# A change to a kernel

A Trainium2 kernel in raw Bass for eight cores. Each change is traced through the code before it is run; then its result is given, and at the end why.

## The inputs

From the reference program:

~~~python
D_MODEL = 1024
BATCH = 8
SEQ = 2048
DEPTH = 1
DEC_BATCH = 128
DEC_SEQ = 8
PAST_LEN = 8192
WINDOW = 128
A_HEADS = 8
A_KV_HEADS = 2
A_HEAD_DIM = 64
A_GROUP = A_HEADS // A_KV_HEADS
B_HEADS = 4
B_KEY_DIM = 128
B_VAL_DIM = 128
CONV_W = 4
DN_CHUNK = 64
CONV_DIM = B_HEADS * (2 * B_KEY_DIM + B_VAL_DIM)
D_FF = 2816
EPS = 1e-6
IN_SIZES = (A_HEADS * A_HEAD_DIM, A_KV_HEADS * A_HEAD_DIM, A_KV_HEADS * A_HEAD_DIM,
            CONV_DIM, B_HEADS * B_VAL_DIM, B_HEADS, B_HEADS, D_MODEL, D_MODEL)
IN_DIM = sum(IN_SIZES)
def setup_inputs(seed: int = 0) -> dict:
    key = jax.random.key(seed)
    ks = iter(jax.random.split(key, 32))
    def nrm(shape, scale=1.0):
        return scale * jax.random.normal(next(ks), shape, jnp.float32)
    def gain(n):
        return 1.0 + 0.02 * nrm((DEPTH, n))
    win_buf = min(WINDOW, PAST_LEN)
    dt = jnp.exp(jax.random.uniform(next(ks), (DEPTH, B_HEADS), jnp.float32, math.log(1e-3), math.log(1e-1)))
    return {
        'x_prompt': nrm((BATCH, SEQ, D_MODEL)),
        'x_sample': nrm((DEC_BATCH, DEC_SEQ, D_MODEL)),
        'cache_swa_k': nrm((DEPTH, DEC_BATCH, win_buf, A_KV_HEADS, A_HEAD_DIM)),
        'cache_swa_v': nrm((DEPTH, DEC_BATCH, win_buf, A_KV_HEADS, A_HEAD_DIM)),
        'state_conv': nrm((DEPTH, DEC_BATCH, CONV_W - 1, CONV_DIM)),
        'state_delta': nrm((DEPTH, DEC_BATCH, B_HEADS, B_KEY_DIM, B_VAL_DIM), 0.1),
        'ffn1_norm_pre': gain(D_MODEL),
        'ffn1_norm_post': gain(D_MODEL),
        'ffn1_w_up': nrm((DEPTH, D_MODEL, 2 * D_FF), D_MODEL ** -0.5),
        'ffn1_w_down': nrm((DEPTH, D_FF, D_MODEL), D_FF ** -0.5),
        'mix_norm_pre': gain(D_MODEL),
        'mix_norm_post': gain(D_MODEL),
        'w_in': nrm((DEPTH, D_MODEL, IN_DIM), D_MODEL ** -0.5),
        'attn_sinks': nrm((DEPTH, A_HEADS)),
        'conv_w': nrm((DEPTH, CONV_W, CONV_DIM), CONV_W ** -0.5),
        'dn_a_log': jnp.log(jax.random.uniform(next(ks), (DEPTH, B_HEADS), jnp.float32, 1.0, 16.0)),
        'dn_dt_bias': jnp.log(jnp.expm1(dt)),
        'dn_out_norm': gain(B_VAL_DIM),
        'w_branch_a': nrm((DEPTH, A_HEADS * A_HEAD_DIM, D_MODEL), (A_HEADS * A_HEAD_DIM) ** -0.5),
        'w_branch_b': nrm((DEPTH, B_HEADS * B_VAL_DIM, D_MODEL), (B_HEADS * B_VAL_DIM) ** -0.5),
        'w_out': nrm((DEPTH, D_MODEL, D_MODEL), D_MODEL ** -0.5),
        'ffn2_norm_pre': gain(D_MODEL),
        'ffn2_norm_post': gain(D_MODEL),
        'ffn2_w_up': nrm((DEPTH, D_MODEL, 2 * D_FF), D_MODEL ** -0.5),
        'ffn2_w_down': nrm((DEPTH, D_FF, D_MODEL), D_FF ** -0.5),
    }
~~~

## The kernel

This version passes the check below. Parts that the changes do not touch are left out, as marked.

~~~python
import numpy as np
import concourse.bass as bass
import concourse.mybir as mybir
from concourse.bass_utils import run_bass_kernel_spmd
F32 = mybir.dt.float32
BF16 = mybir.dt.bfloat16
AF = mybir.ActivationFunctionType
ALU = mybir.AluOpType
AX = mybir.AxisListType
D = 1024
DFF = 2816
NCORE = 8
EPS = 1e-6
NEG = -1e30
CF_NAMES = ['ident', 'ones', 'U_p', 'SL_p', 'U_s', 'SL_s']
CB_NAMES = ['ident', 'ones', 'negid', 'alpha', 'MB_p', 'm_prev', 'm_cur', 'm_prev0', 'm_cur0']
CS_NAMES = ['MB_s', 'BM', 'ms00', 'ms01', 'ms10', 'ms11', 'ms20', 'ms21', 'ms30', 'ms31']
CF = {n: i for i, n in enumerate(CF_NAMES)}
CB = {n: i for i, n in enumerate(CB_NAMES)}
CS = {n: i for i, n in enumerate(CS_NAMES)}
# ... lines 21 to 31 left out
    def by(self, *key):
        assert self.counted.get(key, self.value + self.step) == self.value + self.step, key
        self.value += self.step
        self.counted[key] = self.value
        return self.sem, self.step
    def at(self, *key):
        assert key in self.counted or not self.all_counted, (self.sem.name, key)
        return self.sem, self.counted.get(key, self.step)
# ... lines 40 to 45 left out
    def wait_ge(self, sem, value):
        if self.known.get(sem.name, 0) < value:
            self.known[sem.name] = value
            self.e.wait_ge(sem, value)
# ... lines 50 to 52 left out
        self.at = at
# ... lines 54 to 62 left out
def make_consts():
# ... lines 64 to 73 left out
    cf = np.stack([np.asarray(c[n], np.float32) for n in CF_NAMES], axis=1)
# ... lines 75 to 96 left out
    return [np.ascontiguousarray(a) for a in (cf, cb, cs)]
# ... lines 98 to 105 left out
def bank(k, b, n=512):
# ... lines 107 to 111 left out
def C(k, n):
    return k.cf[:, CF[n], :]
# ... lines 114 to 119 left out
def declare(nc, counted):
    k = Shared()
    k.nc, k.sig = nc, {}
# ... lines 123 to 127 left out
    k.cache_k, k.cache_v = din('cache_k', [16, 128, 128]), din('cache_v', [16, 128, 128])
    k.st_conv, k.st_delta = din('st_conv', [48, 1536]), din('st_delta', [16, 4, 128, 128])
    k.cf_d, k.cb_d = din('cf_in', [128, len(CF_NAMES), 128]), din('cb_in', [128, len(CB_NAMES), 128])
    k.cs_d = din('cs_in', [128, len(CS_NAMES), 128])
# ... lines 132 to 134 left out
    k.w_down = [din('w_down1', [128, 22, D]), din('w_down2', [128, 22, D])]
# ... lines 136 to 140 left out
    k.nk_s, k.nv_s = dout('nk_s', [16, 128, 128]), dout('nv_s', [16, 128, 128])
# ... lines 142 to 150 left out
    k.cf, k.cb = r.put('cf', [len(CF_NAMES), 128], F32), r.put('cb', [len(CB_NAMES), 128], BF16)
# ... lines 152 to 156 left out
    k.wup, k.wdn = r.put('wup', [22, 2, 8, 128], BF16), r.put('wdn', [22, D], BF16)
# ... lines 158 to 191 left out
    k.S, k.tmpS = r.put('S', [4, 128], F32), r.put('tmpS', [4, 128], F32)
# ... lines 193 to 212 left out
    k.nmax, k.rden, k.Obf = r.put('nmax', [8], F32), r.put('rden', [8], F32), r.put('Obf', [512], BF16)
    k.oast = r.put('oast', [2, 4, 128], BF16)
    k.obst = r.put('obst', [2, 4, 128], BF16)
    k.cvout, k.kvout = r.put('cvout', [1536], F32), r.put('kvout', [256], F32)
    last = r.at
    r = Region(nc, sam, W + 135168)
    k.cvd, k.qr, k.rdS = r.put('cvd', [16, 2, 128], BF16), r.put('qr', [4, 128], BF16), r.put('rdS', [512], F32)
    r = Region(nc, last, end)
    k.ck, k.kcT, k.vdup = r.put('ck', [16, 128], BF16), r.put('kcT', [16, 128], BF16), r.put('vdup', [2, 128], BF16)
    r = Region(nc, last, end)
    k.qz = r.put('qz', [16, 128], BF16)
    r = Region(nc, sam, W + 135168)
    k.scraw = r.put('scraw', [1536], F32)
    r = Region(nc, sam, W + 135168)
    k.Sst, k.Ssb = r.put('Sst', [16, 128], F32), r.put('Ssb', [16, 128], BF16)
    r = Region(nc, last, end)
    k.Zk, k.kdm = r.put('Zk', [16 * 136], BF16), r.put('kdm', [16, 128], BF16)
    r = Region(nc, W, pend)
    k.wgate, k.wbr = r.put('wgate', [16, 8, 128], BF16), r.put('wbr', [16, 4, 128], BF16)
    k.wo = r.put('wo', [8, D], BF16)
    r = Region(nc, W + 90112, W + 135168)
    k.hC = [r.put('hC%d' % i, [4, 8, 128], BF16) for i in range(2)]
    k.oaC = [r.put('oaC%d' % i, [4, 4, 128], BF16) for i in range(2)]
    k.obC = [r.put('obC%d' % i, [4, 4, 128], BF16) for i in range(2)]
    r = Region(nc, fence, end)
    k.mT = [r.put('mT%d' % i, [8, 512], BF16) for i in range(2)]
    k.sga = [r.put('sga%d' % i, [512], F32) for i in range(2)]
    k.sgb = [r.put('sgb%d' % i, [512], F32) for i in range(2)]
# ... lines 241 to 247 stand in the diff
        for i in range(2):
            sig('%s%d' % (name, i), 16)
    for j in range(11):
        sig('wup_in%d' % j, 16)
    for j in range(4):
        sig('wdn_in%d' % j, 16)
        sig('wfm_in%d' % j, 16)
        sig('wmrg_in%d' % j, 16)
    for name in (
            'small_exp', 'sq', 'root', 'sg', 'ssq2', 'pe_free', 'stc', 'silu', 'l2ln', 'rn', 'soft_a', 'd2s', 'eg', 'kdsc', 'nt',
            'pt', 'xs', 'sbf', 'osq', 'oln', 'orn', 'p_exp', 'ptA', 'oa', 'kct', 'sgate',
            'negA', 'sinks', 'recip', 'hb', 'hT', 'actT', 'r_sum', 'post', 'soft_v', 'spec', 'sct', 'conv_s', 'conv', 'kqv', 'nn',
            'qkd', 'kdec', 'pw', 'yw', 'vnew', 'tmps', 's_new', 'oz', 'nmax', 'ptD', 'rden', 'onorm', 'oaS', 'mm', 'state',
            'zero', 'x_add', 'hist_in', 'hist_out', 'sqb', 'ug', 'd2b', 'd2i', 'y0', 'qd', 'kde', 'sqq', 'ob', 'kz', 'vz', 'qz',
            'cvz', 'ssb', 'zk', 'kdm', 'mT',
            'tr', 'g_mm', 'u_mm', 'out_mm', 'dense', 'sct_tr', 'l2_mm', 'dec_mm', 'gq', 'dn_tr', 'lvl_mm', 'scan_mm', 'att_mm',
            'gate_mm'):
        sig(name)
    return k
def weave(*lists):
    out = [((i + 0.5) / len(x), n, v) for n, x in enumerate(lists) for i, v in enumerate(x)]
    return [v for _, _, v in sorted(out, key=lambda y: y[:2])]
def next_tiles(groups, gi, i):
    if gi + 1 >= len(groups):
        return []
    n, m = len(groups[gi]), len(groups[gi + 1])
    base = sum(len(g) for g in groups[:gi + 1])
    return [base + j for j in range(m) if j * n // m == i]
def first(groups, gi):
    return sum(len(g) for g in groups[:gi])
def proj_units(gi):
# ... lines 279 to 284 left out
    for i, t in enumerate(MIX_GROUPS[gi]):
# ... lines 286 to 291 left out
def mixer_plan():
    plan = proj_units(0)
    plan.insert(6, ('mtr',))
    sample = ['dec', 'ck', 'kkt', 'a0', 'ntr', 'b0', 'l1', 'c0', 'l2', 'a1', 'l3', 'b1', 'l4', 'c1', 'l5', 'l6', 'yl', 'ss0', 'ss1', 'ss2',
# ... lines 296 to 298 left out
    for gi in range(2, 5):
# ... lines 300 to 325 left out
    gi = 0 if d == 0 else 1 + (d - 1) // 4
# ... lines 327 to 336 left out
def pe_norm_transposes(q, k, w, places):
    S = k.sig
    for j, n in enumerate(places):
        q.wait_ge(*S['hb'].at(w, n))
        if j == 0 and n > 0:
            q.wait_ge(*S['hT'].at(w, n - 1))
        if j >= 2:
            q.wait_ge(*S['hT'].at(w, places[j - 2]))
        pe_transpose(q, k, w, n, j % 2, k.hb[:, n % 2, :])
def up_order(w, gi):
    return (list(range(16, 22)) + list(range(16))) if w == 2 and gi == 0 else list(range(22))
def pe_ffn(q, k, w):
    e, S = q.e, k.sig
    for gi, tiles in enumerate(FFN_GROUPS):
# ... lines 351 to 353 left out
        for i, j in enumerate(up_order(w, gi)):
# ... lines 355 to 367 left out
            x.then_inc(*S['g_mm'].by(w, gi, i))
# ... lines 369 to 375 left out
        for i in range(nt):
# ... lines 377 to 382 left out
            for hh in range(2):
                for j in range(22):
                    if gi == 0 and i == 0 and hh == 0 and j in (0, 6, 12, 17):
                        q.wait_ge(*S['wdn_in%d' % (0, 6, 12, 17).index(j)].at(w))
                    x = e.matmul(bank(k, b + hh), lhsT=k.actT[:, j, i * 128:(i + 1) * 128], rhs=k.wdn[:, j, hh * 512:(hh + 1) * 512],
                                 start=(j == 0), stop=(j == 21))
                x.then_inc(*S['out_mm'].by(w, n, hh))
            pe_norm_transposes(q, k, w, next_tiles(FFN_GROUPS, gi, i))
# ... lines 391 to 397 left out
    S = k.sig
# ... lines 399 to 404 left out
    e, S = q.e, k.sig
    kind, gi, u = p[0], p[1], p[-1]
# ... lines 407 to 413 left out
        e.matmul(bank(k, b, T), lhsT=Cb(k, 'ones'), rhs=k.sqb[:, 0:T], start=True, stop=True).then_inc(*S['dense'].by(u))
# ... lines 415 to 440 left out
def pe_attention(q, k, d, step):
    e, S = q.e, k.sig
    gi, i, sl = where(d)
    g = int(step[1]) if step != 'od' else 0
    rows = slice(g * 64, (g + 1) * 64)
    if step[0] == 'a':
# ... lines 447 to 475 left out
        else:
            q.wait_ge(*S['qz'].at())
            q.wait_ge(*S['cs_in'].at())
# ... lines 479 to 528 left out
def pe_cache_keys(q, k):
    e, S = q.e, k.sig
    q.wait_ge(*S['ck_in'].at())
    for half in range(2):
        for b8 in range(8):
            x = e.transpose(out=bank16(k, 2 + half)[:, hcol(b8)], in_=k.ck[:, half * 8 + b8, :], identity=Cb(k, 'ident'))
        x.then_inc(*S['att_mm'].by('kc', half))
def pe_prep(q, k, d, step):
    e, S = q.e, k.sig
    gi, i, sl = where(d)
    sfx = '_s' if d == 0 else '_p'
    if step == 'dec':
# ... lines 541 to 546 left out
        if d == 0:
            q.wait_ge(*S['cs_in'].at())
        e.matmul(bank(k, 4), lhsT=C(k, 'SL' + sfx), rhs=flat(k.Ug[:, :, :]), start=True, stop=False)
        mb = Cs(k, 'MB_s') if d == 0 else Cb(k, 'MB_p')
        e.matmul(bank(k, 4), lhsT=Cb(k, 'ident'), rhs=heads(mb), start=False, stop=True).then_inc(*S['dec_mm'].by('e', d))
        e.matmul(bank(k, 5), lhsT=C(k, 'ones'), rhs=flat(k.Ug[:, :, :]), start=True, stop=True).then_inc(*S['dec_mm'].by('g', d))
        e.matmul(bank(k, 6, 4), lhsT=C(k, 'SL' + sfx), rhs=k.gcol[sl][:, i, :], start=True, stop=True).then_inc(*S['dec_mm'].by('k', d))
# ... lines 554 to 595 left out
    e, S = q.e, k.sig
# ... lines 597 to 605 left out
    e, S = q.e, k.sig
    gi, i, sl = where(d)
# ... lines 608 to 641 left out
    e, S = q.e, k.sig
    q.wait_ge(*S['oz'].at(d))
    q.wait_ge(*S['sqq'].at(d))
    e.matmul(bank(k, 7), lhsT=Cb(k, 'ones'), rhs=flat(k.osq[:, :, :]), start=True, stop=False)
    e.matmul(bank(k, 7), lhsT=Cb(k, 'alpha'), rhs=flat(k.sqq[:, :, :]), start=False, stop=True).then_inc(*S['scan_mm'].by('n', d))
def pe_scan_sample(q, k, h):
    e, S = q.e, k.sig
# ... lines 649 to 653 left out
    q.wait_ge(*S['ssb'].at(h))
    q.wait_ge(*S['zk'].at(h))
    e.matmul(k.ps[:, 7, hcol(h)], lhsT=k.KQV[0][:, 0, h, 2, :], rhs=Cb(k, 'negid'), start=True, stop=False)
    for b in range(16):
        x = e.matmul(k.ps[:, 7, hcol(h)], lhsT=zk(k, b), rhs=k.Ssb[:, b, :], start=False, stop=(b == 15))
    x.then_inc(*S['scan_mm'].by('x', 0, h))
    q.wait_ge(*S['xs'].at(0, h))
    e.matmul(k.ps[:, 6, hcol(h)], lhsT=k.WT[:, h, :], rhs=k.Xs[:, h, :], start=True, stop=True).then_inc(*S['scan_mm'].by('v', 0, h))
    q.wait_ge(*S['qd'].at(0))
    for b in range(16):
        cols = slice(8 * b, 8 * b + 8)
        e.matmul(k.ps[:, 7, h * 128 + 8 * b:h * 128 + 8 * b + 8], lhsT=k.Ssb[:, b, :], rhs=k.qd[0][:, h, cols],
                 start=(b == 0), stop=False)
    q.wait_ge(*S['vnew'].at(0, h))
    x = e.matmul(k.ps[:, 7, hcol(h)], lhsT=k.vnew[:, h, :], rhs=k.QKd[0][:, h, :], start=False, stop=True)
    x.then_inc(*S['scan_mm'].by('o', 0, h))
    q.wait_ge(*S['kdm'].at(h))
    if h > 0:
        q.wait_ge(*S['state'].at(h - 1))
    for b in range(16):
        x = e.matmul(k.ps[:, 2 + b // 4, hcol(b % 4)], lhsT=k.kdm[:, b, :], rhs=k.vnew[:, h, :], start=True, stop=True)
    x.then_inc(*S['scan_mm'].by('k', 0, h))
def zk(k, b):
    return k.Zk[:, b * 128:(b + 1) * 128]
UNIT = {}
for _p in PLAN:
    if _p[0] in ('pk', 'pq', 'tm', 'conv', 'pz', 'l2', 'spec'):
        UNIT[_p[:-1]] = _p[-1]
# ... lines 682 to 687 stand in the diff
            ch = half * 6 + c6
            x = q.e.transpose(out=k.ps[:, 2 + half, c6 * 48:(c6 + 1) * 48], in_=k.scraw[0:48, hcol(ch)],
                              identity=C(k, 'ident')[0:48, 0:48])
        x.then_inc(*S['sct_tr'].by(half))
    for p in PLAN:
        if p[0] == 'mtr':
            q.wait_ge(*S['post'].at(0, 16))
            pe_mixer_transpose(q, k, 16, 6)
        elif p[0] == 'D':
            step, d = p[1], p[2]
            if step == 'ck':
                q.wait_ge(*S['sct'].at(1))
                pe_cache_keys(q, k)
            elif step in PREP:
                if d == 0 and step == 'dec':
                    q.wait_ge(*S['hT'].at('m', 16))
                pe_prep(q, k, d, step)
            elif step in ATT:
                if d == 0 and step == 'a0':
                    q.wait_ge(*S['kct'].at(1))
                pe_attention(q, k, d, step)
            elif step[:2] == 'ss':
                pe_scan_sample(q, k, int(step[2]))
            elif d == 0:
                if step == 'sn':
                    pe_scan_norm(q, k, 0)
            else:
                pe_scan(q, k, d, step)
        elif p[0] not in ('silu', 'soft'):
            pe_project(q, k, p)
def pe_merge(q, k):
    e, S = q.e, k.sig
    q.wait_ge(*S['oln'].at(16))
    hu = 0
    for gi, tiles in enumerate(MIX_GROUPS):
        nt, sl = len(tiles), gi % 2
        T = nt * 128
        q.wait_ge(*S['hC_in%d' % sl].at(gi))
        for c8 in range(8):
            if gi == 0:
                q.wait_ge(*S['wmrg_in%d' % (c8 // 2)].at(1))
            for half in range(2):
                b = (hu % 3) * 2
                if hu >= 3:
                    q.wait_ge(*S['mm'].at(hu - 3))
                for c in range(8):
                    x = e.matmul(bank(k, b, T), lhsT=k.wgate[:, 2 * c8 + half, c, :], rhs=k.hC[sl][:, 0:nt, c, :],
                                 start=(c == 0), stop=(c == 7))
                x.then_inc(*S['gate_mm'].by('g', hu))
                if c8 == 0:
                    q.wait_ge(*S['oC_in%d' % sl].at(gi, 1))
                src = k.oaC[sl] if half == 0 else k.obC[sl]
                for c in range(4):
                    x = e.matmul(bank(k, b + 1, T), lhsT=k.wbr[:, 2 * c8 + half, c, :], rhs=src[:, 0:nt, c, :],
                                 start=(c == 0), stop=(c == 3))
                x.then_inc(*S['gate_mm'].by('b', hu))
# ... lines 744 to 753 stand in the diff
    q.wait_ge(*S['wo_in'].at())
    q.wait_ge(*S['mT'].at(gi, 7))
    if gi < 4 or i < 2:
        if n > 0:
            q.wait_ge(*S['post'].at(1, n - 1) if gi < 4 or i == 0 else S['mm'].at(79))
    else:
        q.wait_ge(*S['post'].at(1, n - 2))
    for hh in range(2):
        for c in range(8):
            x = e.matmul(bank(k, b + hh), lhsT=k.mT[gi % 2][:, c, i * 128:(i + 1) * 128], rhs=k.wo[:, c, hh * 512:(hh + 1) * 512],
                         start=(c == 0), stop=(c == 7))
        x.then_inc(*S['out_mm'].by(1, n, hh))
def pe_program(e, k):
    q = Engine(e)
    S = k.sig
    q.wait_ge(*S['cb_in'].at())
    q.wait_ge(*S['const_in'].at('last'))
    pe_norm_transposes(q, k, 0, [0, 1, 2, 3])
    pe_ffn(q, k, 0)
    pe_mixer(q, k)
    pe_merge(q, k)
    pe_ffn(q, k, 2)
def act_norm(q, k, w, n):
    e, S = q.e, k.sig
    s = n % 2
    q.wait_ge(*S['Xn_in%d' % s].at(w, n))
    q.wait_ge(*S['sq'].so_far())
    e.activation(out=k.sqj[:, :], in_=k.Xn[:, s, :], func=AF.Square, accum_out=k.ssq[:, s:s + 1]).then_inc(*S['sq'].by(w, n))
    q.wait_ge(*S['sq'].at(w, n))
    if n >= 2:
        q.wait_ge(*S['hb'].at(w, n - 2))
    e.activation(out=k.rstd[:, s:s + 1], in_=k.ssq[:, s:s + 1], func=AF.Sqrt, bias=EPS, scale=1.0 / D).then_inc(*S['root'].by(w, n))
def act_mixer_norm(q, k, n):
    e, S = q.e, k.sig
# ... lines 788 to 796 left out
    e, S = q.e, k.sig
# ... lines 798 to 805 left out
def act_ffn(q, k, w):
    e, S = q.e, k.sig
    for gi, tiles in enumerate(FFN_GROUPS):
        n0, nt = first(FFN_GROUPS, gi), len(tiles)
        T = nt * 128
        for i in range(22):
            q.wait_ge(*S['g_mm'].at(w, gi, i))
# ... lines 813 to 819 left out
        for i in range(nt):
            for m in next_tiles(FFN_GROUPS, gi, i):
                act_norm(q, k, w, m)
# ... lines 823 to 826 left out
    e, S = q.e, k.sig
    kind, gi, u = p[0], p[1], p[-1]
# ... lines 829 to 877 left out
    e, S = q.e, k.sig
# ... lines 879 to 897 left out
    e, S = q.e, k.sig
# ... lines 899 to 908 left out
def act_step(q, k, step, d):
    e, S = q.e, k.sig
    gi, i, sl = where(d)
# ... lines 912 to 967 left out
        q.wait_ge(*S['att_mm'].at('o', d))
        if d >= 2:
            q.wait_ge(*S['oa_out%d' % p].at(d - 2))
        e.copy(out=k.oast[:, p, :, :], in_=bank16(k, 2)[:, 0:512].rearrange("p (c n) -> p c n", n=128)).then_inc(*S['oa'].by(d))
    elif step == 'ck':
        for half in range(2):
            q.wait_ge(*S['att_mm'].at('kc', half))
            e.copy(out=k.kcT[:, half * 8:(half + 1) * 8, :],
                   in_=bank16(k, 2 + half).rearrange("p (b n) -> p b n", n=128)).then_inc(*S['kct'].by(half))
    elif step[:2] == 'ss':
        h = int(step[2])
        q.wait_ge(*S['scan_mm'].at('x', 0, h))
        e.copy(out=k.Xs[:, h, :], in_=k.ps[:, 7, hcol(h)]).then_inc(*S['xs'].by(0, h))
def act_merge(q, k):
    e, S = q.e, k.sig
    hu = 0
    for gi, tiles in enumerate(MIX_GROUPS):
        T = len(tiles) * 128
        for c8 in range(8):
            x = c8 % 2
            if c8 >= 2:
                q.wait_ge(*S['mT'].at(gi, c8 - 2))
            elif gi > 0:
                q.wait_ge(*S['mT'].at(gi - 1, 6 + c8))
            for half in range(2):
                q.wait_ge(*S['gate_mm'].at('g', hu))
                dst = k.sga[x] if half == 0 else k.sgb[x]
                e.activation(out=dst[:, 0:T], in_=bank(k, (hu % 3) * 2, T), func=AF.Sigmoid).then_inc(*S['sgate'].by(hu))
# ... lines 996 to 1008 stand in the diff
    q.wait_ge(*S['const_in'].at('last'))
    e.activation(out=k.negA[:, :], in_=k.smallp[:, 0:4], func=AF.Exp).then_inc(*S['small_exp'].by())
    for n in range(4):
        act_norm(q, k, 0, n)
    act_ffn(q, k, 0)
    for p in PLAN:
        if p[0] == 'mtr':
            act_mixer_norm(q, k, 16)
        elif p[0] == 'D':
            if p[1] == 'dec' and p[2] == 0:
                q.wait_ge(*S['zero'].at())
            act_step(q, k, p[1], p[2])
        elif p[0] == 'silu':
            act_silu(q, k, p[1], p[2])
        elif p[0] == 'soft':
            act_soft(q, k, p[1])
        else:
            act_project(q, k, p)
    act_merge(q, k)
    act_ffn(q, k, 2)
def dve_hb(q, k, w, n):
    e, S = q.e, k.sig
    s = n % 2
    q.wait_ge(*S['root'].at(w, n))
    e.reciprocal(out=k.rstd[:, s:s + 1], in_=k.rstd[:, s:s + 1]).then_inc(*S['recip'].by(w, n))
    q.wait_ge(*S['recip'].at(w, n))
    if n >= 2:
        q.wait_ge(*S['tr'].at(w, n - 2))
    e.tensor_scalar(out=k.hb[:, s, :], in0=k.Xn[:, s, :], scalar1=k.rstd[:, s:s + 1], scalar2=None,
                    op0=ALU.mult).then_inc(*S['hb'].by(w, n))
def dve_evict(q, k, w, n, place, bankno):
    e, S = q.e, k.sig
    q.wait_ge(*S['tr'].at(w, n))
    e.tensor_tensor(out=k.hT[:, :, place * 128:(place + 1) * 128], in0=bank16(k, bankno).rearrange("p (c n) -> p c n", n=128),
                    in1=bc(k.gpreT[:, w, :].unsqueeze(2), [128, 8, 128]), op=ALU.mult).then_inc(*S['hT'].by(w, n))
def dve_mixer_hb(q, k, n):
    e, S = q.e, k.sig
# ... lines 1046 to 1053 left out
    e, S = q.e, k.sig
# ... lines 1055 to 1060 left out
def dve_post(q, k, ph, n, b):
    e, S = q.e, k.sig
    q.wait_ge(*S['ssq2'].at(ph, n, 1))
    q.wait_ge(*S['post'].so_far())
    e.tensor_tensor(out=k.r1[:, :], in0=k.ss2[:, 0:1], in1=k.ss2[:, 1:2], op=ALU.add).then_inc(*S['r_sum'].by(ph, n))
    q.wait_ge(*S['root'].at('p', ph, n))
    e.reciprocal(out=k.r1[:, :], in_=k.r1[:, :]).then_inc(*S['recip'].by('p', ph, n))
    q.wait_ge(*S['recip'].at('p', ph, n))
    q.wait_ge(*S['gpost_in'].at(ph))
    if n > 0:
        q.wait_ge(*S['x_add'].at(ph, n - 1))
    for hh in range(2):
        x = e.scalar_tensor_tensor(out=k.tmp[:, hh * 512:(hh + 1) * 512], in0=bank(k, b + hh), scalar=k.r1[:, 0:1],
                                   in1=k.gpost[:, hh * 512:(hh + 1) * 512], op0=ALU.mult, op1=ALU.mult)
    x.then_inc(*S['post'].by(ph, n))
def dve_ffn(q, k, w):
    e, S = q.e, k.sig
    for gi, tiles in enumerate(FFN_GROUPS):
        n0, nt = first(FFN_GROUPS, gi), len(tiles)
        T = nt * 128
        for i, j in enumerate(up_order(w, gi)):
# ... lines 1082 to 1089 left out
        for i in range(nt):
# ... lines 1091 to 1093 left out
            for m in new[:2]:
                dve_hb(q, k, w, m)
            if w == 0 and i >= 1:
                dve_mixer_hb(q, k, n - 1)
            dve_post(q, k, w, n, 6 if i % 2 == 0 else 4)
            for x, m in enumerate(new):
                dve_evict(q, k, w, m, m - m0, x % 2)
                if x + 2 < len(new):
                    dve_hb(q, k, w, new[x + 2])
# ... lines 1103 to 1105 left out
CONV_NO = {c: i for i, c in enumerate(CONV_ORDER)}
def dve_conv(q, k, p):
    e, S = q.e, k.sig
    gi, ch, u = p[1], p[2], p[3]
# ... lines 1110 to 1129 left out
    e, S = q.e, k.sig
# ... lines 1131 to 1156 left out
def dve_spec(q, k, p):
    e, S = q.e, k.sig
    gi, i, m, u = p[1:]
    q.wait_ge(*S['dense'].at(u))
    if gi > 0:
        q.wait_ge(*S['small_out'].at('sample'))
# ... lines 1163 to 1168 left out
    e, S = q.e, k.sig
# ... lines 1170 to 1175 left out
def dve_step(q, k, step, d):
    e, S = q.e, k.sig
    gi, i, sl = where(d)
# ... lines 1179 to 1240 left out
    elif step[0] == 'c' and step != 'ck':
# ... lines 1242 to 1255 left out
    e, S = q.e, k.sig
# ... lines 1257 to 1263 left out
            q.wait_ge(*S['att_mm'].at('o', d - 1))
        e.tensor_tensor(out=k.Obf[:, g * 256:(g + 1) * 256].rearrange("p (c n) -> p c n", n=64), in0=O[:, :, 0:64],
                        in1=bc(k.rden[:, g * 4:(g + 1) * 4].unsqueeze(2), [128, 4, 64]), op=ALU.mult).then_inc(*S['onorm'].by(d, g))
        return
    if g == 1:
        q.wait_ge(*S['oaS'].at(0))
    e.reciprocal(out=k.rdS[:, :], in_=bank(k, 2)).then_inc(*S['rden'].by(d, g))
    q.wait_ge(*S['rden'].at(d, g))
    for c in range(4):
        h = g * 4 + c
        rows = slice((h % 2) * 64, (h % 2) * 64 + 64)
        x = e.tensor_tensor(out=k.oast[rows, 0, h // 2, :].rearrange("p (b t) -> p b t", t=8),
                            in0=k.ps[rows, 3, :].rearrange("p (b x t) -> p b x t", x=4, t=8)[:, :, c, :],
                            in1=k.rdS[rows, :].rearrange("p (b x t) -> p b x t", x=4, t=8)[:, :, c, :], op=ALU.mult)
    x.then_inc(*S['oaS'].by(g))
def dve_merge(q, k):
    e, S = q.e, k.sig
    hu = 0
    for gi, tiles in enumerate(MIX_GROUPS):
        T = len(tiles) * 128
        for c8 in range(8):
            x = c8 % 2
            for half in range(2):
                q.wait_ge(*S['gate_mm'].at('b', hu))
                q.wait_ge(*S['sgate'].at(hu))
                dst = k.sga[x] if half == 0 else k.sgb[x]
                e.tensor_tensor(out=dst[:, 0:T], in0=bank(k, (hu % 3) * 2 + 1, T), in1=dst[:, 0:T],
                                op=ALU.mult).then_inc(*S['mm'].by(hu))
# ... lines 1292 to 1306 stand in the diff
    q.wait_ge(*S['const_in'].at('last'))
    e.tensor_copy(out=k.shl[:, 0, :], in_=k.smallp[:, 8:16])
    e.tensor_copy(out=k.sks[:, 0, :], in_=k.smallp[:, 20:22]).then_inc(*S['sinks'].by('high'))
    q.wait_ge(*S['sinks'].at('high'))
    e.tensor_tensor(out=k.shl[:, 1, :], in0=k.smallp[:, 8:16], in1=k.shl[:, 0, :], op=ALU.subtract)
    e.tensor_tensor(out=k.sks[:, 1, :], in0=k.smallp[:, 20:22], in1=k.sks[:, 0, :], op=ALU.subtract).then_inc(*S['sinks'].by())
    q.wait_ge(*S['small_exp'].at())
    e.tensor_scalar(out=k.negA[:, :], in0=k.negA[:, :], scalar1=-1.0, scalar2=None, op0=ALU.mult).then_inc(*S['negA'].by())
    new = [0, 1, 2, 3]
    for m in new[:2]:
        dve_hb(q, k, 0, m)
    for m in new:
        dve_evict(q, k, 0, m, m, m % 2)
        if m + 2 < 4:
            dve_hb(q, k, 0, m + 2)
    dve_ffn(q, k, 0)
    for half in range(2):
        q.wait_ge(*S['sct_tr'].at(half))
        e.tensor_copy(out=k.scT[:, half * 6:(half + 1) * 6, :],
                      in_=k.ps[:, 2 + half, 0:288].rearrange("p (c n) -> p c n", n=48)).then_inc(*S['sct'].by(half))
    for p in PLAN:
        if p[0] == 'mtr':
            dve_mixer_hb(q, k, 16)
            dve_mixer_evict(q, k, 16, 6)
        elif p[0] == 'D':
            if p[1] == 'dec' and p[2] == 0:
                q.wait_ge(*S['zero'].at())
            dve_step(q, k, p[1], p[2])
        elif p[0] == 'conv':
            dve_conv(q, k, p)
        elif p[0] == 'soft':
            dve_soft(q, k, p[1])
        elif p[0] == 'l2':
            gi, h = p[1], p[2]
            nt = len(MIX_GROUPS[gi])
            q.wait_ge(*S['rn'].at(gi, h))
            if gi >= 2:
                q.wait_ge(*S['kde'].at(last_of(gi - 2)))
            e.tensor_tensor(out=k.KQV[gi % 2][:, 0:nt, h, 0, :], in0=k.acc[:, h, 0:nt * 128].rearrange("p (t n) -> p t n", n=128),
                            in1=k.rn[:, 0:nt * 128].rearrange("p (t n) -> p t n", n=128), op=ALU.mult).then_inc(*S['kqv'].by(gi, h))
        elif p[0] == 'spec':
            dve_spec(q, k, p)
    dve_merge(q, k)
    dve_ffn(q, k, 2)
def pool_add(q, k, ph, n):
    e, S = q.e, k.sig
    s = n % 2
    q.wait_ge(*S['Xr_in%d' % s].at(ph, n))
    q.wait_ge(*S['post'].at(ph, n))
    e.tensor_tensor(out=k.Xr[:, s, :], in0=k.Xr[:, s, :], in1=k.tmp[:, :], op=ALU.add).then_inc(*S['x_add'].by(ph, n))
# ... lines 1357 to 1365 stand in the diff
        q.wait_ge(*S['u_mm'].at(0, 4, (b1 * 2048 + 4095) // 4096 - 1))
        e.dma_start(out=k.wfm[:, b0:b1, :, :].rearrange("p b c n -> p b (c n)"), in_=k.w_fm[:, b0:b1, :]).then_inc(*S['wfm_in%d' % i].by())
    q.wait_ge(*S['u_mm'].at(0, 4, 11))
    e.dma_start(out=k.wtm[:, :, :], in_=k.w_tm[:, :, :]).then_inc(*S['wtm_in'].by())
def load_merge(q, k):
    e, S = q.e, k.sig
    q.wait_ge(*S['dense'].at(NDENSE - 1))
    q.wait_ge(*S['kqv'].at(4, 3))
    q.wait_ge(*S['conv'].at(4, 11))
    q.wait_ge(*S['silu'].at(4, 'z', 3))
    q.wait_ge(*S['spec'].at(NDENSE - 1))
    q.wait_ge(*S['hist_out'].so_far())
    for i in range(4):
        b = slice(4 * i, 4 * i + 4)
        e.dma_start(out=k.wgate[:, b, :, :].rearrange("p b c n -> p b (c n)"), in_=k.w_gate[:, b, :]).then_inc(*S['wmrg_in%d' % i].by(0))
        e.dma_start(out=k.wbr[:, b, :, :].rearrange("p b c n -> p b (c n)"), in_=k.w_br[:, b, :]).then_inc(*S['wmrg_in%d' % i].by(1))
    e.dma_start(out=k.wo[:, :, :], in_=k.w_o[:, :, :]).then_inc(*S['wo_in'].by())
def pool_mixer_start(q, k):
    e, S = q.e, k.sig
    q.wait_ge(*S['out_mm'].at(0, 16, 1))
    e.dma_start(out=k.cs[:, :, :], in_=k.cs_d[:, :, :]).then_inc(*S['cs_in'].by())
    for s in range(2):
        e.memset(k.Vb[s][:, :, :, 64:65], 1.0)
    e.memset(k.Vb[1][:, 0, :, 0:64], 0.0)
    e.memset(k.kT[1][:, 0:128], 0.0)
    e.memset(k.hist[:, :, :], 0.0).then_inc(*S['zero'].by('W'))
def pool_mixer_rest(q, k):
    e, S = q.e, k.sig
# ... lines 1394 to 1399 left out
    e.dma_start(out=k.ck[:, :, :], in_=k.cache_k.rearrange("b s d -> s b d")).then_inc(*S['ck_in'].by())
    q.wait_ge(*S['sct_tr'].at(1))
    for g in range(2):
        for x in range(2):
            e.dma_start(out=k.cvd[:, :, g, x * 64:(x + 1) * 64], in_=k.cache_v[:, :, g * 64:(g + 1) * 64].rearrange("b s d -> s b d")
                        ).then_inc(*S['cv_in'].by(2 * g + x))
def pool_project(q, k, p):
    e, S = q.e, k.sig
    kind, gi = p[0], p[1]
# ... lines 1409 to 1434 left out
def pool_step(q, k, step, d):
    e, S = q.e, k.sig
    gi, i, sl = where(d)
# ... lines 1438 to 1487 left out
    elif step == 'ck':
# ... lines 1489 to 1491 left out
def pool_sample_attention(q, k):
    e, S = q.e, k.sig
# ... lines 1494 to 1501 left out
    e.memset(k.kcT[:, :, 0:1], 0.0)
    e.memset(k.qz[:, :, :], 0.0).then_inc(*S['cvz'].by('qz'))
    q.wait_ge(*S['cvz'].at('qz'))
    qz = k.qz[:, :, :].rearrange("p (q b) n -> p q b n", b=4)
    for b in range(4):
        for c in range(4):
            x = e.tensor_copy(out=qz[:, :, b, 32 * b + 8 * c:32 * b + 8 * c + 8], in_=qs[:, c, :, b, :])
    x.then_inc(*S['qz'].by())
    q.wait_ge(*S['cv_in'].at(3))
    e.memset(k.cvd[0:1, :, :, :], 0.0).then_inc(*S['cvz'].by())
def pool_sample_scan(q, k, h):
    e, S = q.e, k.sig
    if h == 0:
        q.wait_ge(*S['oaS'].at(1))
        e.memset(k.Zk[:, :], 0.0).then_inc(*S['cvz'].by('zk'))
        q.wait_ge(*S['cvz'].at('zk'))
        q.wait_ge(*S['kdec'].at(0))
    else:
        q.wait_ge(*S['scan_mm'].at('k', 0, h - 1))
        q.wait_ge(*S['zk'].so_far())
    q.wait_ge(*S['state_in'].at(h))
    e.tensor_copy(out=k.Ssb[:, :, :], in_=k.Sst[:, :, :]).then_inc(*S['ssb'].by(h))
    e.tensor_copy(out=k.Zk[:, :].rearrange("p (b n) -> p b n", n=136)[:, :, 0:8],
                  in_=k.kde[0][:, h, :].rearrange("p (b t) -> p b t", t=8)).then_inc(*S['zk'].by(h))
    e.tensor_tensor(out=k.kdm[:, :, :], in0=bc(k.kdec[0][:, h, :].unsqueeze(1), [128, 16, 128]),
                    in1=bc(Cs(k, 'BM')[:, 0:16].unsqueeze(2), [128, 16, 128]), op=ALU.mult).then_inc(*S['kdm'].by(h))
def pool_merge(q, k):
# ... lines 1529 to 1534 stand in the diff
        T = len(tiles) * 128
        for c8 in range(8):
            hu = (gi * 8 + c8) * 2
            q.wait_ge(*S['mm'].at(hu + 1))
            e.tensor_tensor(out=k.mT[gi % 2][:, c8, 0:T], in0=k.sga[c8 % 2][:, 0:T], in1=k.sgb[c8 % 2][:, 0:T],
# ... lines 1540 to 1567 stand in the diff
            if p[1] == 'dec' and p[2] == 14:
                load_merge(q, k)
            if p[1] == 'dec' and p[2] == 0:
                pool_mixer_rest(q, k)
            pool_step(q, k, p[1], p[2])
        elif p[0] in ('conv', 'l2'):
            pool_project(q, k, p)
    pool_merge(q, k)
    for n in range(17):
        pool_add(q, k, 2, n)
def sp_load(q, k, ph, n):
    e, S = q.e, k.sig
    s = n % 2
    if n >= 2:
        q.wait_ge(*S['x_out%d' % s].at(ph, n - 2))
        if ph == 0:
            q.wait_ge(*S['hb'].at('m', n - 2))
    elif ph == 1:
        pass
    elif ph == 2:
        q.wait_ge(*S['x_out%d' % s].at(1, 16 - s))
    t = MIX_SEQ[n] if ph == 1 else FFN_SEQ[n]
    if ph == 0:
        src = k.x_s if t == 16 else k.x_p[t * 128:(t + 1) * 128, :]
    else:
        src = k.x1_d[t] if ph == 1 else k.x2_d[t]
    e.dma_start(out=k.Xr[:, s, :], in_=src).then_inc(*S['Xr_in%d' % s].by(ph, n))
def sp_store(q, k, ph, n):
    e, S = q.e, k.sig
# ... lines 1597 to 1601 left out
    else:
        dst = k.x1_d[t] if ph == 0 else k.x2_d[t]
    e.dma_start(out=dst, in_=k.Xr[:, s, :]).then_inc(*S['x_out%d' % s].by(ph, n))
    if ph == 0:
        q.wait_ge(*S['hT'].at('m', n))
        e.dma_start(out=k.h1_d[t], in_=k.hTm[:, s, :]).then_inc(*S['h1_out%d' % s].by(n))
def sp_norm_load(q, k, w, n):
    e, S = q.e, k.sig
    t = FFN_SEQ[n]
    if n >= 2:
        q.wait_ge(*S['hb'].at(w, n - 2))
    if w == 0:
        src = k.x_s if t == 16 else k.x_p[t * 128:(t + 1) * 128, :]
    else:
        m = MIX_SEQ.index(t)
        q.wait_ge(*S['x_out%d' % (m % 2)].at(1, m))
        src = k.x2_d[t]
    e.dma_start(out=k.Xn[:, n % 2, :], in_=src).then_inc(*S['Xn_in%d' % (n % 2)].by(w, n))
def sp_ffn(q, k, w):
    slots = [(gi, i) for gi, tiles in enumerate(FFN_GROUPS) for i in range(len(tiles))]
    for m in next_tiles(FFN_GROUPS, 0, 0):
        sp_norm_load(q, k, w, m)
    for n, (gi, i) in enumerate(slots):
        sp_load(q, k, w, n)
        for m in next_tiles(FFN_GROUPS, gi, i)[2:]:
            sp_norm_load(q, k, w, m)
        if n + 1 < len(slots):
            for m in next_tiles(FFN_GROUPS, *slots[n + 1])[:2]:
# ... lines 1630 to 1637 stand in the diff
    if gi == 0:
        q.wait_ge(*S['u_mm'].at(0, 4, 21))
    else:
        q.wait_ge(*S['dense'].at(max(u for p, u in UNIT.items() if p[1] == gi - 1)))
    for t in tiles:
        n = FFN_SEQ.index(t)
        q.wait_ge(*S['h1_out%d' % (n % 2)].at(n))
    e.dma_start(out=k.hB[:, 0:len(tiles), :, :].rearrange("p t c n -> p t (c n)"),
                in_=k.h1_d[tiles[0]:tiles[0] + len(tiles)].rearrange("t p x -> p t x")).then_inc(*S['hB_in'].by(gi))
def sp_specials(q, k, gi, i):
    e, S = q.e, k.sig
    out = S['small_out']
    q.wait_ge(*S['spec'].at(UNIT[('spec', gi, i, 3)]))
    if gi == 0:
        for b in range(16):
            e.dma_start(out=k.nk_s[b, 120:128, :], in_=k.kvout[8 * b:8 * b + 8, 0:128]).then_inc(*out.by('nk', b))
            e.dma_start(out=k.nv_s[b, 120:128, :], in_=k.kvout[8 * b:8 * b + 8, 128:256]).then_inc(*out.by('nv', b))
            e.dma_start(out=k.ncv_s[b, :, :], in_=k.cvout[8 * b + 5:8 * b + 8, :]).then_inc(*out.by(*(('ncv', b) if b < 15 else ('sample',))))
    else:
        e.dma_start(out=k.nk_p[:, :], in_=k.kvout[:, 0:128]).then_inc(*out.by('nkp'))
        e.dma_start(out=k.nv_p[:, :], in_=k.kvout[:, 128:256]).then_inc(*out.by('nvp'))
        e.dma_start(out=k.ncv_p[:, :], in_=k.cvout[125:128, :]).then_inc(*out.by('prompt'))
def sp_mixer(q, k):
    e, S = q.e, k.sig
    q.wait_ge(*S['out_mm'].at(0, 16, 1))
    e.dma_start(out=k.scraw[0:48, :], in_=k.st_conv[:, :]).then_inc(*S['scraw_in'].by())
    sp_group_load(q, k, 0)
    sp_store(q, k, 0, 16)
    sp_group_load(q, k, 1)
    for p in PLAN:
# ... lines 1668 to 1671 left out
        elif p[0] == 'D' and p[1] in ('ss0', 'ss1', 'ss2', 'ss3'):
# ... lines 1673 to 1675 left out
            else:
                q.wait_ge(*S['state_out'].at(h - 1))
            e.dma_start(out=k.Sst[:, :, :], in_=k.st_delta[:, h].rearrange("b d e -> d b e")).then_inc(*S['state_in'].by(h))
            q.wait_ge(*S['state'].at(h))
            e.dma_start(out=k.nd_s[:, h].rearrange("b d e -> d b e"), in_=k.Sst[:, :, :]).then_inc(*S['state_out'].by(h))
# ... lines 1681 to 1688 left out
    e.dma_start(out=k.nd_p.rearrange("h d e -> d h e"), in_=k.S[:, :, :]).then_inc(*S['nd_out'].by())
def sp_merge_load(q, k, gi):
    e, S = q.e, k.sig
    tiles, sl = MIX_GROUPS[gi], gi % 2
    ts = slice(tiles[0], tiles[0] + len(tiles))
    if gi >= 2:
        q.wait_ge(*S['gate_mm'].at('b', 16 * (gi - 1) - 1))
    e.dma_start(out=k.hC[sl][:, 0:len(tiles), :, :].rearrange("p t c n -> p t (c n)"),
                in_=k.h1_d[ts].rearrange("t p x -> p t x")).then_inc(*S['hC_in%d' % sl].by(gi))
    e.dma_start(out=k.oaC[sl][:, 0:len(tiles), :, :].rearrange("p t c n -> p t (c n)"),
                in_=k.oa_d[ts].rearrange("t p x -> p t x")).then_inc(*S['oC_in%d' % sl].by(gi, 0))
    e.dma_start(out=k.obC[sl][:, 0:len(tiles), :, :].rearrange("p t c n -> p t (c n)"),
                in_=k.ob_d[ts].rearrange("t p x -> p t x")).then_inc(*S['oC_in%d' % sl].by(gi, 1))
def sp_gpost(q, k, ph):
    q.e.dma_start(out=k.gpost[:, :], in_=k.gpost_d[:, ph, :]).then_inc(*k.sig['gpost_in'].by(ph))
def sp_merge(q, k):
    S = k.sig
    q.wait_ge(*S['oln'].at(16))
    q.wait_ge(*S['oz'].at(16))
    q.wait_ge(*S['sqq'].at(16))
    for s in range(2):
        q.wait_ge(*S['oa_out%d' % s].at(16 - s))
        q.wait_ge(*S['ob_out%d' % s].at(16 - s))
    sp_merge_load(q, k, 0)
    sp_merge_load(q, k, 1)
    q.wait_ge(*S['nd_out'].at())
    sp_gpost(q, k, 1)
    for gi in range(1, 6):
        for i in range(len(MIX_GROUPS[gi - 1])):
            n = first(MIX_GROUPS, gi - 1) + i
# ... lines 1719 to 1749 stand in the diff
    sp_ffn(q, k, 2)
    for s in range(2):
        q.wait_ge(*S['x_out%d' % s].at(2, 16 - s))
    q.wait_ge(*S['nd_out'].at())
    q.wait_ge(*S['small_out'].at('prompt'))
    q.wait_ge(*S['state_out'].at(3))
def build(counted):
    nc = bass.Bass("TRN2", target_bir_lowering=False)
    k = declare(nc, counted)
    with nc.Block() as block:
        @block.tensor
        def _(e):
            pe_program(e, k)
        @block.scalar
        def _(e):
            act_program(e, k)
        @block.vector
        def _(e):
            dve_program(e, k)
        @block.gpsimd
        def _(e):
            pool_program(e, k)
        @block.sync
        def _(e):
            sp_program(e, k)
    return nc
def build_nc():
    counted = {}
    build(counted)
    return build(counted)
def prep_inputs(inp):
# ... lines 1781 to 1810 left out
    shared = {
        'cf_in': carr, 'cb_in': cbarr, 'cs_in': csarr, 'gpost': gpost, 'gpreT': gpreT, 'smallp': smallp, 'convw': convw,
# ... lines 1813 to 1817 left out
    for c in range(NCORE):
# ... lines 1819 to 1821 left out
        m['cache_k'] = f(np.asarray(inp['cache_swa_k'])[0, 16 * c:16 * c + 16].reshape(16, 128, 128))
        m['cache_v'] = f(np.asarray(inp['cache_swa_v'])[0, 16 * c:16 * c + 16].reshape(16, 128, 128))
# ... lines 1824 to 1828 left out
def kernel(**inputs):
# ... lines 1830 to 1842 left out
    nk_s = g('nk_s').reshape(1, 128, 128, 2, 64)
    nv_s = g('nv_s').reshape(1, 128, 128, 2, 64)
    ncv_s = g('ncv_s').reshape(1, 128, 3, 1536)
    nd_s = g('nd_s').reshape(1, 128, 4, 128, 128)
    return (y_p, y_s, nk_p, nv_p, ncv_p, nd_p, nk_s, nv_s, ncv_s, nd_s)
~~~

## The check

Each version is built for the chip and then run in the instruction-level simulator with its race detector on. The run must end, and the outputs must be finite and agree with the reference within bounds. A version can fail by a data race, a semaphore race, a deadlock, NaN or inf, wrong values, a read of memory that it has not written, or a refusal by the build. The simulator fills memory that was never written with NaN and refuses most reads of bytes that still belong to an earlier tile.

## Change 1, to the kernel above

~~~diff
--- before.py
+++ after.py
@@ -241,7 +241,7 @@
     k.ps = nc.alloc_psum_tensor("ps", [128, 8, 512], F32)
     def sig(name, step=1):
         k.sig[name] = Signal(nc, name, counted, step)
-    for name in ('const_in', 'cb_in', 'gpost_in', 'scraw_in', 'cs_in', 'ck_in', 'cv_in', 'state_in', 'state_out', 'nd_out',
+    for name in ('const_in', 'cf_in', 'cb_in', 'gpost_in', 'scraw_in', 'cs_in', 'ck_in', 'cv_in', 'state_in', 'state_out', 'nd_out',
                  'small_out', 'hB_in', 'wo_in', 'wtm_in'):
         sig(name, 16)
     for name in ('Xn_in', 'Xr_in', 'x_out', 'h1_out', 'oa_out', 'ob_out', 'hC_in', 'oC_in'):
@@ -682,6 +682,7 @@
 def pe_mixer(q, k):
     S = k.sig
     q.wait_ge(*S['scraw_in'].at())
+    q.wait_ge(*S['cf_in'].at())
     q.wait_ge(*S['hT'].at('m', 15))
     for half in range(2):
         for c6 in range(6):
@@ -744,10 +745,12 @@
                 hu += 1
             if gi > 0 and c8 % 2 == 1 and c8 // 2 < len(MIX_GROUPS[gi - 1]):
                 pe_output(q, k, gi - 1, c8 // 2, 6)
-    for i in range(4):
+    q.wait_ge(*S['mm'].at(78))
+    pe_norm_transposes(q, k, 2, [0, 1])
+    pe_output(q, k, 4, 0, 6)
+    pe_norm_transposes(q, k, 2, [2, 3])
+    for i in range(1, 4):
         pe_output(q, k, 4, i, 6 if i % 2 == 0 else 4)
-        if i % 2 == 1:
-            pe_norm_transposes(q, k, 2, [i - 1, i])
 def pe_output(q, k, gi, i, b):
     e, S = q.e, k.sig
     n = first(MIX_GROUPS, gi) + i
@@ -996,13 +999,12 @@
                 hu += 1
             if gi > 0 and c8 % 2 == 1 and c8 // 2 < len(MIX_GROUPS[gi - 1]):
                 act_post(q, k, 1, first(MIX_GROUPS, gi - 1) + c8 // 2, 6)
-    act_norm(q, k, 2, 0)
-    act_norm(q, k, 2, 1)
+            if gi == 4 and c8 in (4, 6):
+                act_norm(q, k, 2, c8 // 2 - 2)
+    act_norm(q, k, 2, 2)
+    act_norm(q, k, 2, 3)
     for i in range(4):
         act_post(q, k, 1, first(MIX_GROUPS, 4) + i, 6 if i % 2 == 0 else 4)
-        if i % 2 == 1 and i == 1:
-            act_norm(q, k, 2, 2)
-            act_norm(q, k, 2, 3)
 def act_program(e, k):
     q = Engine(e)
     S = k.sig
@@ -1292,15 +1294,16 @@
                 hu += 1
             if gi > 0 and c8 % 2 == 1 and c8 // 2 < len(MIX_GROUPS[gi - 1]):
                 dve_post(q, k, 1, first(MIX_GROUPS, gi - 1) + c8 // 2, 6)
-    dve_hb(q, k, 2, 0)
-    dve_hb(q, k, 2, 1)
-    for i in range(4):
+            if gi == 4 and c8 in (5, 7):
+                dve_hb(q, k, 2, (c8 - 5) // 2)
+    for m in range(2):
+        dve_evict(q, k, 2, m, m, m)
+        dve_hb(q, k, 2, m + 2)
+    dve_post(q, k, 1, 13, 6)
+    for m in range(2, 4):
+        dve_evict(q, k, 2, m, m, m % 2)
+    for i in range(1, 4):
         dve_post(q, k, 1, first(MIX_GROUPS, 4) + i, 6 if i % 2 == 0 else 4)
-        if i % 2 == 1:
-            for m in (i - 1, i):
-                dve_evict(q, k, 2, m, m, m % 2)
-                if m + 2 < 4:
-                    dve_hb(q, k, 2, m + 2)
 def dve_program(e, k):
     q = Engine(e)
     S = k.sig
@@ -1357,9 +1360,9 @@
 def load_up(q, k, w, pair):
     q.e.dma_start(out=k.wup[:, 2 * pair:2 * pair + 2, :, :, :].rearrange("p j g c n -> p j (g c n)"),
                   in_=k.w_up[w // 2][:, 2 * pair:2 * pair + 2, :]).then_inc(*k.sig['wup_in%d' % pair].by(w))
-def load_down(q, k, w):
-    for i, (j0, j1) in enumerate([(0, 6), (6, 12), (12, 17), (17, 22)]):
-        q.e.dma_start(out=k.wdn[:, j0:j1, :], in_=k.w_down[w // 2][:, j0:j1, :]).then_inc(*k.sig['wdn_in%d' % i].by(w))
+def load_down(q, k, w, part):
+    j0, j1 = ((0, 6), (6, 12), (12, 17), (17, 22))[part]
+    q.e.dma_start(out=k.wdn[:, j0:j1, :], in_=k.w_down[w // 2][:, j0:j1, :]).then_inc(*k.sig['wdn_in%d' % part].by(w))
 def load_projections(q, k):
     e, S = q.e, k.sig
     for i, (b0, b1) in enumerate([(0, 5), (5, 9), (9, 17), (17, 21)]):
@@ -1529,6 +1532,8 @@
     e, S = q.e, k.sig
     q.wait_ge(*S['oln'].at(16))
     q.wait_ge(*S['oz'].at(16))
+    q.wait_ge(*S['oC_in0'].at(0, 1))
+    q.wait_ge(*S['oC_in1'].at(1, 1))
     for pair in range(8, 11):
         load_up(q, k, 2, pair)
     for gi, tiles in enumerate(MIX_GROUPS):
@@ -1540,28 +1545,40 @@
                             op=ALU.add).then_inc(*S['mT'].by(gi, c8))
             if gi == 4 and c8 % 2 == 1:
                 load_up(q, k, 2, c8 // 2)
+            if gi == 4 and c8 == 4:
+                load_up(q, k, 2, 4)
             if gi > 0 and c8 % 2 == 1 and c8 // 2 < len(MIX_GROUPS[gi - 1]):
                 pool_add(q, k, 1, first(MIX_GROUPS, gi - 1) + c8 // 2)
-    load_up(q, k, 2, 4)
+    pool_add(q, k, 1, 13)
     load_up(q, k, 2, 5)
-    load_down(q, k, 2)
-    for n in range(13, 16):
-        pool_add(q, k, 1, n)
+    pool_add(q, k, 1, 14)
+    load_down(q, k, 2, 0)
+    pool_add(q, k, 1, 15)
     q.wait_ge(*S['out_mm'].at(1, 16, 1))
     load_up(q, k, 2, 6)
+    pool_add(q, k, 1, 16)
     load_up(q, k, 2, 7)
-    pool_add(q, k, 1, 16)
+    for part in range(1, 4):
+        load_down(q, k, 2, part)
 def pool_program(e, k):
     q = Engine(e)
     S = k.sig
     e.dma_start(out=k.cb[:, :, :], in_=k.cb_d[:, :, :]).then_inc(*S['cb_in'].by())
-    for pair in range(11):
+    for n in range(2):
+        q.wait_ge(*S['Xn_in%d' % n].at(0, n))
+    load_up(q, k, 0, 0)
+    load_up(q, k, 0, 1)
+    for n in range(2, 4):
+        q.wait_ge(*S['Xn_in%d' % (n % 2)].at(0, n))
+    for pair in range(2, 11):
         load_up(q, k, 0, pair)
-    load_down(q, k, 0)
+    for part in range(4):
+        load_down(q, k, 0, part)
     for n in range(17):
         if n == 13:
             load_projections(q, k)
         pool_add(q, k, 0, n)
+    q.wait_ge(*S['cf_in'].at())
     pool_mixer_start(q, k)
     for p in PLAN:
         if p[0] == 'D':
@@ -1630,8 +1647,14 @@
                 sp_norm_load(q, k, w, m)
         if n > 0:
             sp_store(q, k, w, n - 1)
+        if w == 0 and n == 6:
+            sp_caches(q, k)
     if w == 2:
         sp_store(q, k, w, 16)
+def sp_caches(q, k):
+    e, S = q.e, k.sig
+    e.dma_start(out=k.nk_s[:, 0:120, :], in_=k.cache_k[:, 8:128, :]).then_inc(*S['small_out'].by('ck'))
+    e.dma_start(out=k.nv_s[:, 0:120, :], in_=k.cache_v[:, 8:128, :]).then_inc(*S['small_out'].by('cv'))
 def sp_group_load(q, k, gi):
     e, S = q.e, k.sig
     tiles = MIX_GROUPS[gi]
@@ -1719,31 +1742,30 @@
             sp_load(q, k, 1, n)
             if n > 0:
                 sp_store(q, k, 1, n - 1)
+            if gi == 4 and i == 0:
+                sp_norm_load(q, k, 2, 0)
+                sp_norm_load(q, k, 2, 1)
             if gi == 5 and i == 0:
                 sp_norm_load(q, k, 2, 2)
                 sp_norm_load(q, k, 2, 3)
         if gi + 1 <= 4:
             sp_merge_load(q, k, gi + 1)
-        if gi == 4:
-            for n in range(2):
-                sp_norm_load(q, k, 2, n)
     sp_store(q, k, 1, 16)
     q.wait_ge(*S['post'].at(1, 16))
     sp_gpost(q, k, 2)
 def sp_program(e, k):
     q = Engine(e)
     S = k.sig
-    e.dma_start(out=k.cf[:, :, :], in_=k.cf_d[:, :, :]).then_inc(*S['const_in'].by('cf'))
+    sp_norm_load(q, k, 0, 0)
+    sp_norm_load(q, k, 0, 1)
     e.dma_start(out=k.gpreT[:, :, :], in_=k.gpreT_d[:, :, :]).then_inc(*S['const_in'].by('gpreT'))
     e.dma_start(out=k.smallp[:, :], in_=k.smallp_d[:, :]).then_inc(*S['const_in'].by('smallp'))
     e.dma_start(out=k.convw[:, :, :], in_=k.convw_d[:, :, :]).then_inc(*S['const_in'].by('last'))
-    sp_norm_load(q, k, 0, 0)
-    sp_norm_load(q, k, 0, 1)
-    sp_gpost(q, k, 0)
     sp_norm_load(q, k, 0, 2)
     sp_norm_load(q, k, 0, 3)
-    e.dma_start(out=k.nk_s[:, 0:120, :], in_=k.cache_k[:, 8:128, :]).then_inc(*S['small_out'].by('ck'))
-    e.dma_start(out=k.nv_s[:, 0:120, :], in_=k.cache_v[:, 8:128, :]).then_inc(*S['small_out'].by('cv'))
+    e.dma_start(out=k.cf[:, :, :], in_=k.cf_d[:, :, :]).then_inc(*S['cf_in'].by())
+    q.wait_ge(*S['g_mm'].at(0, 0, 4))
+    sp_gpost(q, k, 0)
     sp_ffn(q, k, 0)
     sp_mixer(q, k)
     sp_merge(q, k)
~~~

### Trace

1. Hunks in order.
- `declare`: new DMA signal `cf_in`, step 16.
- `pe_mixer`: waits `cf_in`.
- `pe_merge` tail: waits `mm(78)`, transposes of norm tiles 0,1 (banks 0,1), output 13 (banks 6,7), transposes 2,3, outputs 14 to 16.
- `act_merge`: norms 0,1 go inside group 4 (c8 = 4, 6); norms 2,3 go before the last four posts.
- `dve_merge`: `dve_hb` 0,1 at c8 = 5, 7; evictions 0,1 before post 13, evictions 2,3 before post 14.
- `load_down`: one part per call.
- `pool_merge`: two `oC_in` waits, pair 4 at c8 = 4, other loads reordered around the adds.
- `pool_program`: `Xn_in` waits before up loads, `cf_in` wait before `pool_mixer_start`.
- SP: `sp_caches` at n == 6; norm loads 0,1 at gi == 4, i == 0; `cf` load and `sp_gpost(0)` later.

2. Does any reader of `k.cf` precede its load? `const_in` now totals 48 and `at('last')` follows that count. PE reads `C(k,'ident')` for the `scraw` transposes, after its new `cf_in` wait. The norm transposes use bf16 `hb`; `pe_transpose` is not printed, but every printed bf16 transpose takes `Cb`, covered by `cb_in`. Pool waits `cf_in`, then increments `zero`; ACT and DVE wait `zero` at the first `dec`. Printed readers are ordered.

3. Can the new start block? SP issues Xn 0 and 1, then the constants up to `'last'`, then load 2, which waits `hb(0,0)`. DVE needs `const_in` 48 and root(0,0); both inputs are issued already. Pool waits `Xn_in0` = 16, `Xn_in1` = 16, issues pairs 0,1, then waits 32 on each. The second 16 on slot 0 is issued only after `hb(0,0)`, so no other increment can stand in for the first 16. SP then waits `g_mm(0,0,4)`: PE needs pairs 0 to 2 and tiles 0 to 3, all issued without SP's further help. `gpost` is read only after `gpost_in`. No cycle.

4. `small_out`: `ck` and `cv` move to n == 6 but still precede the 48 sample stores, so `'sample'` has the same total. Rows 0:120 and 120:128 of `nk_s` stay disjoint.

5. Are Pool's `oC_in` waits ambiguous? `oC_in0` reaches 32 from the two group 0 loads. Group 2's loads on that semaphore follow `gate_mm('b',15)`, which follows PE's own wait for 32. `oC_in1` works the same way one group later. SP issues both initial loads without needing `pool_merge`.

6. Early weight loads in bytes. A `wup` pair is 2·2·8·128·2 = 8192. `wgate` fills 0 to 32768, `wbr` 32768 to 49152, `wo` 49152 to 65536. Pair 4 covers `wbr` rows 0 to 7, read at c8 0 to 3; it is loaded after `mm(hu+1)` at gi 4, c8 4, hence after those matmuls. Pair 5 (rows 8 to 15) follows `mm(79)`. Pairs 6,7 lie on `wo` and follow `out_mm(1,16,1)`. `wdn` part 0 is 6·2048 = 12288 bytes over `hC0` and half of `hC1`; Pool has passed `mm(79)`, so every `hC`, `oaC`, `obC` read has finished. Parts 1 to 3 come later still. These close.

7. Early norm loads. At gi 4, i 0 SP has issued stores through n = 8. The order lists are not printed; with tile 16 first in the mixer order, tiles 0 and 1 are m = 1, 2 and tiles 2, 3 are m = 3, 4, all stored. `x_out` is waited in any case. Loads 2,3 wait `hb(2,0)`, `hb(2,1)`, so both Xn slots are free.

8. PSUM in the merge tail. hu 77, 78, 79 use banks 4/5, 0/1, 2/3. `mm(78)` reads bank 1 and itself waited `sgate(78)`, the reader of bank 0. Transposes 0,1 therefore enter free banks. Transposes 2,3 wait `hT(2,1)`, which covers both evictions. Output 13 in bank 6 waits `post(1,12)`; output 14 in bank 4 waits `mm(79)`; outputs 15 and 16 wait posts 13 and 14. No engine pair meets on a bank here.

9. Is there a cycle between PE, ACT, DVE and SP? ACT at c8 = 4 needs Xn load 0, issued with tile 9. DVE at c8 = 5 runs `post(1,11)` then `hb(2,0)`; at c8 = 7 `post(1,12)` then `hb(2,1)`. ACT increments `root` as norm 0, post 11, norm 1, post 12, which satisfies DVE's order. ACT norm 2 needs Xn load 2, which SP issues after storing 12; that needs `x_add(1,12)`, reached by Pool at c8 = 7. DVE evicts 0, makes hb 2, evicts 1, makes hb 3, then waits for post 13's sums. PE reaches output 13 after transposes 0,1 only. ACT reaches post 13 after norm 3, which needs `hb(2,1)`. Pool then adds 13, 14, 15, waits `out_mm(1,16,1)`, adds 16. Every wait has an earlier source.

10. `hb` slots: `hb(2,2)` waits `tr(2,0)`. `rstd` and `ssq`: norm 2 waits `hb(2,0)` before rewriting `rstd`. `hT` is evicted after DVE's `mm(79)`, so the merge matmuls are over. Outputs still read `mT` and `wo`, as outputs 15, 16 did beside the earlier evictions. `sga` may still be read by Pool for `mT(4,7)` while `hT` is written; the address of `hT` is not printed, though the merge buffers begin at `fence`.

11. What did the removed order supply? Before, evictions 2,3 came after `post(1,16)`, so a PE wait for `hT(2,3)` also freed banks 4 to 7. Now `hT(2,3)` precedes posts 14 to 16. Does `pe_ffn(2)` enter banks 4 to 7 early? Its down projection needs `actT`; if DVE produces that it follows `post(1,16)` in DVE order, but the producer is not shown. The up projection's banks and waits are left out. One fact bears on it: between FFN groups 1 and 2, counted from 0, `next_tiles` gives m = 1, so the only transpose falls at i = 0 and its `hT` cannot cover posts of i = 1 to 3. The FFN therefore cannot rest on `hT` alone there if up matmuls use banks 4 to 7; it uses other banks or carries its own waits. That does not prove such a wait for w = 2, gi = 0. The question stays open on unseen lines, with no printed failure.

12. Weighing: the loads, semaphores and tail order all close on printed lines. The riskiest new access is the transposes into banks 0/1 straight after the merge, closed by `q.wait_ge(*S['mm'].at(78))`. The residual danger is a PSUM race at the start of the second FFN, where `hT(2,3)` no longer implies `post(1,16)`. The forecast is a pass, with that data race as the main alternative.

Verdict before the run: it passes the check (chance of passing: 69 in 100).

### Result

The version passed the check. It also gave the right result on a Trainium2 chip.

## Why change 1 passed

A near version failed with a data race:

~~~text
PsumBankConflict: PSUM bank conflict (core 0): PE WRITE(ps) and the earlier Activation READ(ps) both use PSUM bank 0, partitions 0-31, and nothing orders them: the earlier instruction is Activation instruction #1111 and engine PE is only synchronized with Activation instructions through #1108.
Prior Instruction I-14946 : ACT Activation out=[dt.float32@sga1_172_set:[[512, 128], [1, 512]]] in=[dt.float32@ps_set:[[4096, 128], [1, 512]], 0, 1, 0] func=ActivationFunctionType.Sigmoid  update:S[sgate]++1
[cut]
~~~

From that version to this one:

~~~diff
--- before.py
+++ after.py
@@ -746,5 +746,5 @@
             if gi > 0 and c8 % 2 == 1 and c8 // 2 < len(MIX_GROUPS[gi - 1]):
                 pe_output(q, k, gi - 1, c8 // 2, 6)
-    q.wait_ge(*S['mm'].at(77))
+    q.wait_ge(*S['mm'].at(78))
     pe_norm_transposes(q, k, 2, [0, 1])
     pe_output(q, k, 4, 0, 6)
~~~

The riskiest place is the first transpose after the merge in `pe_merge`. With five groups of 16 half-units, the last `hu` used is 79. `(hu % 3) * 2` puts 77 in banks 4/5, 78 in 0/1 and 79 in 2/3. `pe_norm_transposes(q, k, 2, [0, 1])` writes banks 0 and 1.

Its own wait on `hb(2,0)` is no guard: DVE now makes that tile at `gi == 4`, `c8 == 5`, before `mm(78)`. The line that holds is `q.wait_ge(*S['mm'].at(78))`: DVE waits `S['sgate'].at(hu)` before each multiply, so `mm(78)` stands behind the Sigmoid's read of bank 0 and its own read of bank 1.

The near version waited for `mm(77)`. Its message names a PE write against an Activation Sigmoid into `sga1` reading bank 0, which fits `hu` 78 (`c8` 7, half 0). The PSUM page supplies the rule: two engines on one bank and quadrant at once collide on hardware, so an order is needed.

In the earlier kernel the transposes followed `pe_output(q, k, 4, 1, 4)`, which waits `S['mm'].at(79)`.

The trace in hindsight. Step 8 decided it: it recounted `hu` 77 to 79, matched banks 0/1 to 78, and closed them through `sgate(78)`. 

Steps 7 and 11 lean on `MIX_SEQ`, `MIX_GROUPS` or `FFN_GROUPS`, whose definitions are not printed; step 10 leaves the address of `hT` open, and step 11 the up projection's banks and waits. The pass shows that the checker met no unordered access at those places in this version. It does not show which left-out line orders the start of the second FFN.

To carry over. When transposes are moved ahead of outputs whose waits had guarded their PSUM banks, take the last loop index that used each bank and check that the new wait covers both the ScalarE and the VectorE read of it.
